# A change to a kernel

A Trainium2 kernel in raw Bass. Each change is traced through the code before it is run; then its result is given, and at the end why.

## The inputs

From the reference program:

~~~python
D_MODEL = 1024
BATCH = 1
SEQ = 256
DEPTH = 2
CHUNK = 64
N_MIXERS = 2
RMS_EPS = 1e-6
SWA_WINDOW = 128
SWA_CHUNKS = SWA_WINDOW // CHUNK
A_HEADS = 16
A_KV_HEADS = 4
A_GROUP = A_HEADS // A_KV_HEADS
A_HEAD_DIM = 64
A_Q_DIM = A_HEADS * A_HEAD_DIM
A_KV_DIM = A_KV_HEADS * A_HEAD_DIM
A_QKV_DIM = A_Q_DIM + 2 * A_KV_DIM
B_QK_HEADS = 8
B_V_HEADS = 16
B_HEAD_DIM = 128
B_QK_DIM = B_QK_HEADS * B_HEAD_DIM
B_V_DIM = B_V_HEADS * B_HEAD_DIM
B_CONV_DIM = 2 * B_QK_DIM + B_V_DIM
B_IN_DIM = B_CONV_DIM + B_V_DIM + 2 * B_V_HEADS
CONV_WIDTH = 4
D_FF_DENSE = 2816
N_EXPERTS = 8
TOP_K = 2
D_FF_EXPERT = 3584
kernel_name = 'hybrid_swa_sink_gdn_moe_trunk'
_drawn_inputs = setup_inputs
def setup_inputs(seed: int = 0) -> dict:
    key = jax.random.key(seed)
    ks = jax.random.split(key, 24)
    n_a = (DEPTH + 1) // 2
    n_b = DEPTH // 2
    f32 = jnp.float32
    def w(k, shape, fan_in):
        return jax.random.normal(k, shape, f32) * (fan_in ** -0.5)
    dt = jnp.exp(jax.random.uniform(ks[9], (n_b, B_V_HEADS), f32, np.log(1e-3), np.log(1e-1)))
    return {
        'x': jax.random.normal(ks[0], (BATCH, SEQ, D_MODEL), f32),
        'norm_g': 1.0 + 0.02 * jax.random.normal(ks[1], (DEPTH, 2, D_MODEL), f32),
        'final_norm_g': 1.0 + 0.02 * jax.random.normal(ks[2], (D_MODEL,), f32),
        'attn_w_qkv': w(ks[3], (n_a, D_MODEL, A_QKV_DIM), D_MODEL),
        'attn_b_qkv': 0.02 * jax.random.normal(ks[4], (n_a, A_QKV_DIM), f32),
        'attn_sinks': 0.5 * jax.random.normal(ks[5], (n_a, A_HEADS), f32),
        'attn_w_o': w(ks[6], (n_a, A_Q_DIM, D_MODEL), A_Q_DIM),
        'dn_w_in': w(ks[7], (n_b, D_MODEL, B_IN_DIM), D_MODEL),
        'dn_conv_w': w(ks[8], (n_b, CONV_WIDTH, B_CONV_DIM), CONV_WIDTH),
        'dn_a_log': jnp.log(jax.random.uniform(ks[10], (n_b, B_V_HEADS), f32, 1.0, 16.0)),
        'dn_dt_bias': dt + jnp.log(-jnp.expm1(-dt)),
        'dn_norm_g': 1.0 + 0.02 * jax.random.normal(ks[11], (n_b, B_HEAD_DIM), f32),
        'dn_w_o': w(ks[12], (n_b, B_V_DIM, D_MODEL), B_V_DIM),
        'ffn_w_gate': w(ks[13], (n_a, D_MODEL, D_FF_DENSE), D_MODEL),
        'ffn_w_up': w(ks[14], (n_a, D_MODEL, D_FF_DENSE), D_MODEL),
        'ffn_w_down': w(ks[15], (n_a, D_FF_DENSE, D_MODEL), D_FF_DENSE),
        'moe_w_router': w(ks[16], (n_b, D_MODEL, N_EXPERTS), D_MODEL),
        'moe_w_gate': w(ks[17], (n_b, N_EXPERTS, D_MODEL, D_FF_EXPERT), D_MODEL),
        'moe_w_up': w(ks[18], (n_b, N_EXPERTS, D_MODEL, D_FF_EXPERT), D_MODEL),
        'moe_w_down': w(ks[19], (n_b, N_EXPERTS, D_FF_EXPERT, D_MODEL), D_FF_EXPERT),
    }
def setup_inputs(seed=0):
    import zlib
    import numpy as np
    out = dict(_drawn_inputs(seed))
    spreads = {}
    factors = {}
    for name, (base, spread) in spreads.items():
        noise = np.random.default_rng([zlib.crc32(name.encode()), seed]).standard_normal(out[name].shape)
        drawn = base * np.exp(spread * noise) if base else spread * noise
        out[name] = jnp.asarray(drawn.astype(out[name].dtype))
    for name, factor in factors.items():
        out[name] = (out[name] * factor).astype(out[name].dtype)
    return out
~~~

## The kernel

This version passes the check below. Parts that the changes do not touch are left out, as marked.

~~~python
from contextlib import ExitStack
import numpy as np
import concourse.bass as bass
from concourse import mybir
ALU = mybir.AluOpType
ACT = mybir.ActivationFunctionType
F32 = mybir.dt.float32
F32R = mybir.dt.float32r
I32 = mybir.dt.int32
U32 = mybir.dt.uint32
AX_X = mybir.AxisListType.X
P = 128
SEQ = 256
TB = SEQ // P
D = 1024
KT = D // P
# ... lines 17 to 26 left out
GROUPS = 4
GH = VH // GROUPS
IN_DIM = 2 * QK_DIM + 2 * V_DIM + 2 * VH
NE = 8
# ... lines 31 to 54 left out
    at, out = 0, []
# ... lines 56 to 60 left out
def alibi():
# ... lines 62 to 64 left out
    first = a.copy()
    first[:, :, :CHUNK] = -BIG
    return np.ascontiguousarray(np.stack([first, a]).astype(np.float32).reshape(2, P, PAIRS * P))
def trunk(nc, x, norm_g, final_norm_g, w_qkv, b_qkv, sinks, w_o, w_in, conv_w, a_log, dt_bias, dn_norm_g,
# ... lines 69 to 71 left out
    bank = [psum[:, n * 512:(n + 1) * 512] for n in range(8)]
# ... lines 73 to 76 left out
    def at(name, n, kb, dt=F32, parts=P):
        return nc.alloc_sbuf_tensor_at(name, [parts, n], dt, offset=base + int(kb * KB))
# ... lines 79 to 84 left out
    X = at("X", TB * D, 112)[:, :].rearrange("p (b d) -> p b d", b=TB)
    tabs = at("tabs", 10 * P, 120)
    par = at("par", 964, 128)
    S = at("S", GH * BH, 131.875)[:, :].rearrange("p (h d) -> p h d", h=GH)
    W0 = 133.875
# ... lines 90 to 107 left out
    onhi = at("onhi", 4 * SEQ, W0 + 20, F32R)
    onlo = at("onlo", 4 * SEQ, W0 + 24, F32R)
    prj_v = at("prj_v", TB * 512, W0 + 4)[:, :].rearrange("p (b d) -> p b d", b=TB)
    attnT, wT = eight("attnT", 28), eight("wT", 32)
    cvall = at("cvall", 8 * SEQ, W0 + 36)[:, :].rearrange("p (n f) -> p n f", n=8)
# ... lines 113 to 127 left out
    h2hi = at("h2hi", TB * D, W0 + 0, F32R)[:, :].rearrange("p (b d) -> p b d", b=TB)
    h2lo = at("h2lo", TB * D, W0 + 8, F32R)[:, :].rearrange("p (b d) -> p b d", b=TB)
# ... lines 130 to 140 left out
    h2_rows = nc.dram_tensor("h2_rows", [SEQ, D], F32).ap()
    y_rows = nc.dram_tensor("y_rows", [2 * SEQ + P, D], F32).ap()
    xg_rows = at("xg", KT * SLOTS, W0 + 22)
    xg = xg_rows[:, :].rearrange("p (t k s) -> p t k s", t=TILES, k=KT)
# ... lines 145 to 148 left out
    esil = at("esil", TILES * 512, W0 + 36)[:, :].rearrange("p (t c) -> p t c", t=TILES)
    ehid = at("ehid", TILES * 256, W0 + 57)
    ehT = [at(f"ehT{n}", TILES * 256, W0 + 60 + 3 * n) for n in range(2)]
    selr = at("selr", TB * TILES * P, W0 + 54)[:, :].rearrange("p (b t s) -> p b t s", b=TB, t=TILES)
# ... lines 153 to 158 stand in the diff
    small_at = [0]
    def small(n):
        a = par[:, small_at[0]:small_at[0] + n]
        small_at[0] += n
        return a
    ms, rs = small(2), small(2)
# ... lines 165 to 167 left out
    gcol = small(4 * KT)
    ba = small(TB * 2 * VH)
    sink16 = small(HEADS)
    convw = small(P)
    convw_v = convw.rearrange("p (w t) -> p w t", w=4)
    alog, dtb = small(VH), small(VH)
# ... lines 174 to 179 stand in the diff
    topi = small(TB * NE)
    gt, e2, cnt = small(4), small(4), small(1)
    assert small_at[0] <= 964
    ranks = at("ranks", 6 * NE, 125.5)
    spare = at("spare", 512, 125.75, F32R)
    own, earlier = ranks[:, 0:3 * NE], ranks[:, 3 * NE:6 * NE]
    wba = at("wba", KT * 2 * VH, W0 + 72.0 - 1)
# ... lines 187 to 189 left out
    grow = at("grow", P, 132.875, parts=4 * KT)
    def tb_(name):
        return tabs[:, TABLE[name]:TABLE[name] + P]
    ident = tb_("ident")
    with ExitStack() as ctx:
        def sem(name):
            if name not in sems:
                sems[name] = ctx.enter_context(nc.semaphore(name))
            return sems[name]
# ... lines 199 to 202 left out
        gain_loaded = sem("gain_loaded")
# ... lines 204 to 281 left out
        STEPS = 4
# ... lines 283 to 290 left out
        LAST_BANKS = (6, 7, 0, 1, 2, 3, 4, 5)
# ... lines 292 to 311 left out
        def _(sp):
            x_rows = x[0].rearrange("(b p) d -> p b d", p=P)
            sp.dma_start(ident, tab[:, 0:P]).then_inc(ident_loaded, 16)
            sp.dma_start(X[:, :, 0:D // 2], x_rows[:, :, 0:D // 2]).then_inc(x_loaded, 16)
            sp.dma_start(grow[:, :], norm_g.rearrange("l n (k p) -> (l n k) p", p=P)).then_inc(sem("rows_loaded"), 16)
            sp.dma_start(cwrow[:, :], conv_w[0].rearrange("w (t c) -> (w t) c", c=P)).then_inc(sem("rows_loaded"), 16)
            sp.dma_start(X[:, :, D // 2:], x_rows[:, :, D // 2:]).then_inc(x_late, 16)
            def panel(n, parts, free):
                if free is not None:
                    sp.wait_ge(lo_ready, free)
# ... lines 322 to 329 left out
                for src in parts:
                    width = src.shape[2]
                    sp.dma_start(dst[:, :, at_:at_ + width], src).then_inc(landed[n % RAW], 16)
# ... lines 333 to 337 left out
            sp.dma_start(bqkv[:, :], b_qkv.partition_broadcast(P)[:, 0]).then_inc(bias_loaded, 16)
            upto(3, RAW)
            sp.dma_start(abias, ali.rearrange("n p f -> p n f")).then_inc(bias_loaded, 16)
            sp.dma_start(sink16, sinks.partition_broadcast(P)[:, 0]).then_inc(bias_loaded, 16)
            upto(RAW, P_WO)
            sp.dma_start(tabs[:, P:], tab[:, P:10 * P]).then_inc(tab_loaded, 16)
            sp.dma_start(alog, a_log.partition_broadcast(P)[:, 0]).then_inc(loads, 16)
            sp.dma_start(dtb, dt_bias.partition_broadcast(P)[:, 0]).then_inc(loads, 16)
            sp.dma_start(wr.rearrange("p (k e) -> p k e", k=KT), w_router[0].rearrange("(k p) e -> p k e", p=P)).then_inc(loads, 16)
            upto(P_WO, P_FFN + 3)
            sp.wait_ge(sem("x_ready"), 2)
            sp.dma_start(wba[:, :].rearrange("p (k n) -> p k n", k=KT),
                         w_in[:, IN_DIM - 2 * VH:].rearrange("(k p) n -> p k n", p=P)).then_inc(phase_b_params, 16)
            sp.dma_start(ngain[:, :], dn_norm_g.partition_broadcast(P)[:, 0]).then_inc(phase_b_params, 16)
            upto(P_FFN + 3, P_MOE)
            sp.wait_ge(sem("o_done"), TB * GROUPS)
            sp.dma_start(gain3[:, :], norm_g[1, 1:2, :].partition_broadcast(P)[:, 0]).then_inc(gain_loaded, 16)
            sp.dma_start(late[:, :], tab[:, 10 * P:12 * P]).then_inc(sem("late_loaded"), 16)
            def expert_panel(n, src):
                sp.dma_start(expert_slot(n)[:, :].rearrange("p (k n) -> p k n", k=src.shape[1]), src)\
                    .then_inc(landed[(n - P_MOE) % RING], 16)
            def in_rows(w, e, c, i):
                n, width = (4, 512) if c == ECH - 1 else (2, 1024)
                s_ = w[bass.ds(e, 1), :, c * 1024:c * 1024 + width].rearrange("a (p k) n -> p (a k) n", k=KT)
                return s_[:, n * i:n * i + n, :]
            down_rows = e_down.rearrange("e r n -> (e r) n")
            def head():
                for i in range(RING):
                    if i < 2:
                        sp.wait_ge(panel_used, PROJ[GROUPS - 1, 5] + 1)
                    elif i < 8:
                        sp.wait_ge(lo_ready, P_MOE - 6 + i - 2 + 1)
                    else:
                        sp.wait_ge(panel_used, P_MOE - 3 + (i - 8) // 2 + 1)
                    expert_panel(P_MOE + i, in_rows((e_gate, e_up)[i % 2], 0, i // 8, i % 8 // 2))
            def body(e, it, following):
                def panel_of(i, src):
                    sp.wait_ge(panel_used, it * EP + (B_MOE + i - RING + 1))
                    expert_panel(B_MOE + i, src)
                def gate_up(c, e_, at_, first, end):
                    for j in range(first, end):
# ... lines 379 to 396 left out
            head()
            sp.wait_ge(sem("npass_ready"), 1)
            final = last_turn(sp)
            with sp.Fori(0, final) as it:
# ... lines 401 to 407 stand in the diff
                sp.dma_start(out[0, b * P:(b + 1) * P, :], H3[:, b, :]).then_inc(sem("out_stored"), 16)
            sp.wait_ge(sem("out_stored"), 16 * TB)
        @block.gpsimd
        def _(pool):
            pool.memset(halfneg, -0.5).then_inc(sem("pool_const"), 1)
            pool.wait_ge(sem("pool_const"), 1)
            def rsqrt(dst, src, n, asked, count, scale):
                pool.wait_ge(sem(asked), count)
                pool.tensor_scalar(src, src, scale, EPS, ALU.mult, ALU.add).then_inc(sem("mean_ready"), 1)
                powers[0] += 1
                pool.wait_ge(sem("mean_ready"), powers[0])
                pool.tensor_tensor(dst, src, halfneg[:, 0:n], ALU.pow).then_inc(sem("rs_ready"), 1)
# ... lines 420 to 426 left out
            rsqrt(rs, ms, 2, "ms_ready", 1, 1.0 / D)
# ... lines 428 to 432 left out
            for m in range(1, 3):
                rsqrt(rs, ms, 2, "ms_ready", m + 1, 1.0 / D)
            pool.wait_ge(sem("x_ready"), 2)
# ... lines 436 to 455 left out
            for g in range(GROUPS):
# ... lines 457 to 477 left out
                i.then_inc(sem("zg_ready"), 1)
                if g + 1 < GROUPS:
                    pool.wait_ge(sem("dTT_psum"), 2 * (LEVELS - 1) * (g + 1))
                    spread_g(g + 1)
# ... lines 482 to 489 stand in the diff
                pool.wait_ge(sem("scatter_rows_ready"), it + 1)
                pool.wait_ge(sem("pool_const"), it * 2 + 2)
                pool.tensor_tensor(rowcol[:, 3:4], halfneg[:, 0:1], halfneg[:, 1:2], ALU.mult).then_inc(sem("pool_const"), 1)
                for t in range(TILES):
# ... lines 494 to 512 left out
            pool.dma_start(chosen, y_rows[0:2 * SEQ, :].rearrange("(k b p) d -> p k b d", b=TB, p=P)).then_inc(sem("chosen_loaded"), 16)
            rsqrt(rs, ms, 2, "ms_ready", 5, 1.0 / D)
        @block.scalar
        def _(act):
            chain = [0]
            def link(i):
                chain[0] += 1
                i.then_inc(sem("act_chain"), 1)
                act.wait_ge(sem("act_chain"), chain[0])
            def hi(n, v):
# ... lines 523 to 525 left out
                if v == 0:
                    act.copy(whi[:, PANEL // 2:PANEL], raw[:, PANEL // 2:PANEL]).then_inc(hi_ready, 1)
                    return
                act.copy(slot(whi, n, SPLIT), slot(raw, n, RAW)).then_inc(hi_ready, 1)
            hi_panels = Split(hi)
            def split_hi(norm):
                for j in range(4):
                    act.wait_ge(sem("hT_psum"), 4 * norm + j + 1)
                    for k in range(2 * j, 2 * j + 2):
                        i = act.activation(xhi[:, k * SEQ:(k + 1) * SEQ], bank[j][:, k % 2 * SEQ:(k % 2 + 1) * SEQ],
                                           ACT.Copy, scale=gcol[:, norm * KT + k:norm * KT + k + 1])
                    i.then_inc(sem("xhi_ready"), 1)
            def sum_squares():
                for b in range(TB):
                    i = act.activation(squares[:, b, :], X[:, b, :], ACT.Square, accum_out=ms[:, b:b + 1])
                i.then_inc(sem("ms_ready"), 1)
# ... lines 542 to 546 left out
            act.copy(whi[:, 0:PANEL // 2], raw[:, 0:PANEL // 2]).then_inc(sem("first_half_hi"), 1)
# ... lines 548 to 555 left out
            act.copy(vsh[HD:P, 1, :], qkv[0:HD, 1, QKV - 256:]).then_inc(sem("vsh_ready"), 1)
            hi_panels.upto(4)
            def heads_sb(f0, f1, step):
                for f in range(f0, f1, step):
                    act.wait_ge(sem("head_psum"), f + 1)
                    act.copy(head_dst(f), head_src(f)).then_inc(sem("head_sb"), 1)
# ... lines 562 to 602 left out
            act.wait_ge(sem("rs_ready"), 2)
            for c in range(FCH + 1):
                if c < FCH:
# ... lines 606 to 613 left out
                    act.copy(hhi[:, :], bank[2]).then_inc(sem("hhi_ready"), 1)
# ... lines 615 to 617 left out
            act.copy(hhi[:, 0:256], wba[:, :]).then_inc(sem("wba_hi"), 1)
            sum_squares()
            hi_panels.upto(P_IN + 2)
            act.wait_ge(sem("gates_psum"), 1)
            act.copy(hid[0:2 * VH, 0:SEQ], bank[4][0:2 * VH, 0:SEQ]).then_inc(sem("baT_ready"), 1)
            act.wait_ge(sem("rs_ready"), 3)
# ... lines 624 to 632 left out
            def gate_sums():
                act.wait_ge(sem("gates_psum"), 3)
                act.activation(egc, bank[5][:, 0:32], ACT.Exp)
                act.copy(gc, bank[5][:, 0:32]).then_inc(sem("gate_act"), 1)
# ... lines 637 to 654 left out
            def outputs_hi(g):
                for f in range(2):
                    act.wait_ge(sem("on_psum"), 2 * g + f + 1)
                    act.copy(onhi[:, f * 512:(f + 1) * 512], bank[f]).then_inc(sem("onhi_ready"), 1)
# ... lines 659 to 669 left out
            for g in range(GROUPS):
# ... lines 671 to 673 left out
                for t in range(8):
                    if t % 4 == 0:
                        act.wait_ge(sem("ch_psum"), 2 * g + t // 4 + 1)
                    act.activation(cvall[:, t, :], conv_src(t), ACT.Copy, scale=tap(g, t, 3)).then_inc(sem("tap_ready"), 1)
# ... lines 678 to 688 left out
                for b in range(TB):
                    i = act.copy(qk[:, 4 * b:4 * b + 4, :], four(4 + b))
# ... lines 691 to 698 left out
                for b in range(TB):
                    i = act.copy(qkT[:, 4 * b:4 * b + 4, :], four(b))
                i.then_inc(sem("qkT_ready"), 1)
                act.wait_ge(sem("qdT_psum"), g + 1)
                for b in range(TB):
                    i = act.copy(qdecT[:, 4 * b:4 * b + 4, :], four(4 + b))
                i.then_inc(sem("qdT_ready"), 1)
                ahead(2)
                for lv in range(1, LEVELS):
                    u = g * (LEVELS - 1) + lv - 1
                    if lv < LEVELS - 1:
                        for q in range(2):
                            act.wait_ge(*((sem("TT_ready"), 4 * (u - 1) + 2 * q + 2) if lv > 1 else (sem("TT0_ready"), 2 * g + 2)))
                            for b in range(TB):
                                n_ = slice(4 * b + 2 * q, 4 * b + 2 * q + 2)
                                i = act.copy(of_blocks(Ec[:, n_, :], lv, None), of_blocks(TT[:, n_, :], lv, 0))
                            i.then_inc(sem("Ec_ready"), 1)
                    for q in range(2):
                        act.wait_ge(sem("T_psum"), 2 * u + q + 1)
                        act.copy(Tc[:, 2 * q:2 * q + 2, :], bank[q][:, 0:256].rearrange("p (h f) -> p h f", h=2))\
# ... lines 719 to 723 left out
                for b in range(TB):
                    act.wait_ge(sem("v_psum"), g * TB + b + 1)
                    act.copy(vnew, bank[2].rearrange("p (h d) -> p h d", h=GH)).then_inc(sem("v_ready"), 1)
                    if b == 0:
                        act.wait_ge(sem("wT_psum"), g + 1)
                        for bb in range(TB):
                            i = act.copy(wT[:, 4 * bb:4 * bb + 4, :], four(4 + bb))
# ... lines 731 to 736 left out
                                           accum_out=ss8[:, 4 * b + h:4 * b + h + 1])
                    i.then_inc(sem("sq_ready"), 1)
            outputs_hi(GROUPS - 1)
            hi_panels.upto(P_MOE - 1)
# ... lines 741 to 749 stand in the diff
                act.activation(esil[64:P, :, 0:n_], src[0:64, :, 0:n_], ACT.Silu).then_inc(sem("esil_ready"), 1)
            def picked_rows(done):
                for h in range(2):
                    act.wait_ge(sem("pick_psum"), done + (h + 1))
                    act.copy(picked[:, h * 512:(h + 1) * 512], bank[6 + h]).then_inc(sem("picked_ready"), 1)
            def gathered_sb():
                for h in range(2):
                    act.wait_ge(sem("gath_psum"), h + 1)
                    rows_ = bank[6 + h].rearrange("p (k s) -> p k s", k=4)[:, :, 0:SLOTS]
                    act.copy(xg[:, :, 4 * h:4 * h + 4, :].rearrange("p t k i -> p k t i"),
                             rows_.rearrange("p k (t i) -> p k t i", t=TILES)).then_inc(sem("xg_ready"), 1)
            def output_row(used, dst, name):
                act.wait_ge(panel_used, used)
                act.copy(dst[:, 0:512], bank[3])
                act.copy(dst[:, 512:768], bank[4][:, 0:256]).then_inc(sem(name), 1)
            def body(it, last):
# ... lines 766 to 770 left out
                if last:
                    act.wait_ge(sem("selT_psum"), 1)
                    act.copy(selTr[:, 0:512], bank[6])
                    act.copy(selTr[:, 512:768], bank[7][:, 0:256]).then_inc(sem("selT_ready"), 1)
# ... lines 775 to 785 left out
            final = last_turn(act)
            with act.Fori(0, final) as it:
                body(it, False)
            body(final, True)
            act.wait_ge(panel_used, final * EP + (P_MOE + EP))
# ... lines 791 to 797 stand in the diff
        def _(dve):
            chain = [0]
            def link(i):
                chain[0] += 1
                i.then_inc(sem("dve_chain"), 1)
                dve.wait_ge(sem("dve_chain"), chain[0])
            def lo(n, v):
                if v == 0:
                    h_ = slice(0, PANEL // 2)
                    dve.wait_ge(sem("first_half_hi"), 1)
                    dve.tensor_tensor(wlo[:, h_], raw[:, h_], whi[:, h_].bitcast(F32), ALU.subtract)\
# ... lines 809 to 811 left out
                    dve.tensor_tensor(wlo[:, h_], raw[:, h_], whi[:, h_].bitcast(F32), ALU.subtract).then_inc(lo_ready, 1)
                    return
                dve.wait_ge(hi_ready, v + 1)
                dve.tensor_tensor(slot(wlo, n, SPLIT), slot(raw, n, RAW), slot(whi, n, SPLIT).bitcast(F32),
                                  ALU.subtract).then_inc(lo_ready, 1)
            lo_panels = Split(lo)
            def split_lo(norm):
                for j in range(4):
                    dve.wait_ge(sem("xhi_ready"), 4 * norm + j + 1)
                    for k in range(2 * j, 2 * j + 2):
                        s_ = slice(k * SEQ, (k + 1) * SEQ)
                        i = dve.scalar_tensor_tensor(out=xlo[:, s_], in0=bank[j][:, k % 2 * SEQ:(k % 2 + 1) * SEQ],
                                                     scalar=gcol[:, norm * KT + k:norm * KT + k + 1],
                                                     in1=xhi[:, s_].bitcast(F32), op0=ALU.mult, op1=ALU.subtract)
                    i.then_inc(sem("xlo_ready"), 1)
            def add_y(used, nth):
                for h in range(2):
                    dve.wait_ge(*((panel_used, used) if h else (sem("half_rows"), nth)))
                    for b in range(TB):
                        s_ = X[:, b, h * 512:(h + 1) * 512]
                        i = dve.tensor_tensor(s_, s_, bank[4 + 2 * b + h], ALU.add)
                    i.then_inc(sem("x_ready"), 1)
            dve.memset(spare[:, :].bitcast(F32), 0.0).then_inc(sem("spare_ready"), 1)
            dve.memset(sa[:, 0:1], 0.0).then_inc(sem("warm_ready"), 1)
# ... lines 836 to 838 left out
            dve.tensor_copy(convw, bank[4][:, 4 * KT:4 * KT + P])
            dve.tensor_copy(gcol, bank[4][:, 0:4 * KT]).then_inc(sem("gcol_ready"), 1)
            dve.wait_ge(sem("gcol_ready"), 1)
            split_lo(0)
            for c in range(3):
                lo_panels.upto(min(2 * c + 3, P_WO))
                dve.wait_ge(panel_used, 2 * c + 2)
                dve.wait_ge(sem("rs_ready"), 1)
# ... lines 847 to 860 left out
            def largest(n):
# ... lines 862 to 871 left out
                dve.tensor_tensor(es[n], sink8, mx[n], ALU.subtract).then_inc(sem("max_ready"), 1)
# ... lines 873 to 907 left out
            for c in range(FCH + 1):
                if c < FCH:
# ... lines 910 to 912 left out
                    for b in range(TB):
                        s_ = slice(b * 256, b * 256 + 256)
                        i = dve.scalar_tensor_tensor(out=hid[:, s_], in0=bank[b][:, 256:512], scalar=rs[:, b:b + 1],
# ... lines 916 to 919 left out
                    dve.tensor_tensor(hlo[:, :], bank[2], hhi[:, :].bitcast(F32), ALU.subtract)\
# ... lines 921 to 925 left out
            dve.tensor_tensor(hlo[:, 0:256], wba[:, :], hhi[:, 0:256].bitcast(F32), ALU.subtract).then_inc(sem("wba_lo"), 1)
            lo_panels.upto(P_IN + 2)
            dve.wait_ge(sem("gates_psum"), 2)
            dve.wait_ge(sem("rs_ready"), 3)
            for b in range(TB):
                i = dve.tensor_scalar(ba[:, b * 32:(b + 1) * 32], bank[4][:, SEQ + b * 32:SEQ + (b + 1) * 32], rs[:, b:b + 1], None, ALU.mult)
# ... lines 932 to 937 left out
            dve.tensor_scalar(beta, beta, 1.0, None, ALU.add)
            link(dve.tensor_tensor(two(sa), a2, twice(dtb), ALU.add))
            dve.reciprocal(beta, beta)
            link(dve.tensor_scalar(sb_, sa, -1.0, None, ALU.mult))
            dve.tensor_tensor(sb_, sa, sb_, ALU.max).then_inc(sem("gate_dve"), 1)
            dve.wait_ge(sem("gate_act"), 2)
            link(dve.scalar_tensor_tensor(out=sb_, in0=sa, scalar=0.0, in1=sb_, op0=ALU.max, op1=ALU.add))
# ... lines 945 to 949 left out
            dve.tensor_tensor(etail, bank[5][:, 32:64], gc, ALU.subtract).then_inc(sem("gate_dve"), 1)
            dve.wait_ge(sem("gate_act"), 4)
            lo_panels.upto(P_IN + 6)
            dve.wait_ge(tab_loaded, 16)
            dve.wait_ge(loads, 48)
# ... lines 955 to 960 stand in the diff
                    i = dve.tensor_scalar(prj_v[:, b, :], bank[6 + b], rs[:, b:b + 1], None, ALU.mult)
                i.then_inc(sem("prj_v_ready"), 1)
            def outputs_lo(g):
                for f in range(2):
                    dve.wait_ge(sem("onhi_ready"), 2 * g + f + 1)
                    s_ = slice(f * 512, (f + 1) * 512)
                    dve.tensor_tensor(onlo[:, s_], bank[f], onhi[:, s_].bitcast(F32), ALU.subtract).then_inc(sem("onlo_ready"), 1)
            def add_outputs(g, h, first_bank):
                dve.wait_ge(panel_used, WO[g, h] + 1)
                for b in range(TB):
                    s_ = X[:, b, h * 512:(h + 1) * 512]
                    i = dve.tensor_tensor(s_, s_, bank[first_bank(b, h)], ALU.add)
                return i
            def add_second_outputs(g, b):
                dve.wait_ge(*((panel_used, WO[g, 1] + 1) if b else (sem("block0_psum"), OUT_BLOCK0[g])))
                s_ = X[:, b, 512:]
                dve.tensor_tensor(s_, s_, bank[6 + b], ALU.add).then_inc(sem("outputs_added"), 1)
            def conv_taps(g, half):
                for w in (2, 1, 0):
                    s_ = 3 - w
                    for t in range(4 * half, 4 * half + 4):
                        if w == 2:
                            dve.wait_ge(sem("tap_ready"), 8 * g + t // 2 * 2 + 2)
                        i = dve.scalar_tensor_tensor(out=cvall[:, t, s_:], in0=conv_src(t)[:, 0:SEQ - s_],
                                                     scalar=tap(g, t, w), in1=cvall[:, t, s_:], op0=ALU.mult, op1=ALU.add)
# ... lines 986 to 989 left out
            for g in range(GROUPS):
# ... lines 991 to 999 left out
                dve.tensor_reduce(ss8, qkT, AX_X, ALU.add).then_inc(sem("qk_sums"), 1)
                dve.wait_ge(sem("R_psum"), g + 1)
                for b in range(TB):
                    col = gc[:, b * VH + g * GH:b * VH + g * GH + GH].unsqueeze(2).broadcast_to([P, GH, P])
                    i = dve.tensor_tensor(E[:, 4 * b:4 * b + 4, :], bank[b].rearrange("p (n f) -> p n f", n=4), col, ALU.subtract)
# ... lines 1005 to 1008 left out
                dve.wait_ge(sem("rs_ready"), 3 + 3 * g + 1)
# ... lines 1010 to 1042 left out
                for b in range(TB):
                    dve.wait_ge(sem("TT0_psum"), 2 * g + b + 1)
                    dve.tensor_tensor(TT[:, 4 * b:4 * b + 4, :], eye, bank[b].rearrange("p (n f) -> p n f", n=4), ALU.subtract)\
                        .then_inc(sem("TT0_ready"), 1)
                ahead(2)
                for lv in range(1, LEVELS):
# ... lines 1049 to 1060 left out
                    for q in range(2):
                        dve.wait_ge(sem("dTT_psum"), 2 * u + q + 1)
                        for b in range(TB):
                            d_ = of_blocks(bank[2 + 2 * b + q][:, 0:128].rearrange("p (h f) -> p h f", h=2), lv, None)
                            t_ = of_blocks(TT[:, 4 * b + 2 * q:4 * b + 2 * q + 2, :], lv, 1)
                            dve.tensor_tensor(t_, t_, d_, ALU.subtract).then_inc(sem("TT_ready"), 1)
# ... lines 1067 to 1070 left out
                for b in range(TB):
# ... lines 1072 to 1074 left out
                    elif g + 1 < GROUPS:
                        projected_v(g + 1)
                        ahead(9)
                    dve.wait_ge(sem("rs_ready"), 3 + 3 * g + 2 + b)
# ... lines 1079 to 1084 left out
            outputs_lo(GROUPS - 1)
            lo_panels.upto(P_MOE - 1)
            for h in range(2):
                add_outputs(GROUPS - 1, h, lambda b, h: 4 + 2 * b + h).then_inc(sem("x_ready"), 1)
            dve.wait_ge(sem("x_ready"), 6)
            for b in range(TB):
# ... lines 1091 to 1103 stand in the diff
                eT = ehT[0 if even else 1]
                dve.wait_ge(sem("esil_ready"), u + 1)
                if earlier_:
                    dve.wait_ge(sem("ehT_ready"), u)
                for s in range(2):
# ... lines 1109 to 1121 left out
            def select_last(turn):
                for b in range(TB):
                    for t in range(TILES):
                        i = dve.tensor_scalar(selr[:, b, t, :], iota32, float(TILE * t), pos[:, b, bass.ds(turn, 1)],
                                              ALU.add, ALU.is_equal)
                i.then_inc(sem("selr_ready"), 1)
            def add_chosen():
                dve.wait_ge(sem("chosen_loaded"), 16)
                for k in range(2):
                    for b in range(TB):
                        i = dve.scalar_tensor_tensor(out=X[:, b, :], in0=chosen[:, k, b, :], scalar=gt[:, 2 * k + b:2 * k + b + 1],
                                                     in1=X[:, b, :], op0=ALU.mult, op1=ALU.add)
                    link(i)
            def body(it, last):
# ... lines 1136 to 1148 left out
                if not last:
                    dve.wait_ge(sem("rows_gathered"), it * 16 * TILES + 16 * TILES + 16)
                    for t in range(TILES):
                        i = dve.transpose(xg[:, t, :, :], picked[:, t * 256:(t + 1) * 256].rearrange("p (j k) -> p k j", k=KT))
                    i.then_inc(sem("xg_ready"), 2)
                if last:
                    add_chosen()
                    return
                hidden(it * ECH + 4, True, True)
            def next_turn_rows(count, numbers):
# ... lines 1159 to 1168 stand in the diff
            link(i)
            for b in range(TB):
                i = dve.max_index(topu[:, b * NE:(b + 1) * NE], top[:, b * NE:(b + 1) * NE], lg[:, b * NE:(b + 1) * NE])
            link(i)
# ... lines 1173 to 1175 left out
            for b in range(TB):
                dve.tensor_scalar(oh1[:, b * NE:(b + 1) * NE], tb_("iota")[:, 0:NE], i3[:, b, 0:1], None, ALU.is_equal)
                i = dve.tensor_scalar(oh2[:, b * NE:(b + 1) * NE], tb_("iota")[:, 0:NE], i3[:, b, 1:2], None, ALU.is_equal)
            link(i)
            msk = own[:, 0:TB * NE]
            dve.tensor_tensor(earlier[:, NE:2 * NE], oh1[:, 0:NE], oh2[:, 0:NE], ALU.add)
            link(dve.tensor_tensor(msk, oh1, oh2, ALU.add))
# ... lines 1183 to 1196 stand in the diff
            dve.tensor_scalar(tmp8[:, 0:1], cnt, 2.0 * SLOTS + 0.5, 1.0, ALU.is_gt, ALU.mult)
            link(dve.tensor_scalar(cnt, cnt, float(SLOTS) + 0.5, 1.0, ALU.is_gt, ALU.mult))
            link(dve.tensor_tensor(cnt, cnt, tmp8[:, 0:1], ALU.add))
            link(dve.tensor_copy(npass[:, :], cnt))
# ... lines 1201 to 1204 left out
            link(dve.scalar_tensor_tensor(out=pos32, in0=over1, scalar=-float(TILE), in1=pos, op0=ALU.mult, op1=ALU.add))
            link(dve.scalar_tensor_tensor(out=pos32, in0=over2, scalar=-float(TILE), in1=pos32, op0=ALU.mult, op1=ALU.add))
            select32(0)
            link(dve.tensor_reduce(rowcol[:, 2:3], tb_("tri"), AX_X, ALU.add))
            for b in range(TB):
                i = dve.tensor_scalar(rowcol[:, b:b + 1], rowcol[:, 2:3], -1.0, 128.0 + b * P, ALU.mult, ALU.add)
            link(i)
            for b in range(TB):
                i = dve.tensor_scalar(dest[:, b, 0:NE], oh2[:, b * NE:(b + 1) * NE], float(SEQ), rowcol[:, b:b + 1], ALU.mult, ALU.add)
            link(i)
            for p in range(1, PASSES):
                i = dve.tensor_copy(dest[:, :, p * NE:(p + 1) * NE], dest[:, :, 0:NE])
            link(i)
            link(dve.scalar_tensor_tensor(out=dest, in0=dest, scalar=-2.0 * SEQ, in1=pos[:, :, 0:TURNS],
                                          op0=ALU.add, op1=ALU.subtract))
# ... lines 1220 to 1224 left out
            for t, rows_ in lists:
                i = dve.tensor_tensor(tilerow[:, :, :, t], rows_, tilerow[:, :, :, t + 1], ALU.subtract)
            link(i)
            for t, rows_ in lists:
                i = dve.tensor_tensor(tilerow[:, :, :, t + 1], tilerow[:, :, :, t + 1], tilerow[:, :, :, t + 2], ALU.subtract)
# ... lines 1230 to 1233 left out
            link(dve.tensor_scalar(gt[:, 0:2], e2[:, 0:2], 1.0, None, ALU.add))
            link(dve.reciprocal(gt[:, 0:2], gt[:, 0:2]))
            link(dve.tensor_tensor(gt[:, 2:4], gt[:, 0:2], e2[:, 0:2], ALU.mult))
            for b in range(TB):
                e_ = slice(b * NE + NE - 1, b * NE + NE)
                i = dve.tensor_scalar(cmb[:, b:b + 1], oh1[:, e_], gt[:, b:b + 1], None, ALU.mult)
            link(i)
            for b in range(TB):
                e_ = slice(b * NE + NE - 1, b * NE + NE)
                i = dve.scalar_tensor_tensor(out=cmb[:, b:b + 1], in0=oh2[:, e_], scalar=gt[:, 2 + b:3 + b], in1=cmb[:, b:b + 1],
                                             op0=ALU.mult, op1=ALU.add)
# ... lines 1245 to 1254 left out
            for b in range(TB):
                for h in range(2):
                    dve.wait_ge(sem("last_comb_psum"), 2 * b + h + 1)
                    first = LAST_BANKS[4 * b + 2 * h]
                    y_ = psum[:, first * 512:(first + 2) * 512].rearrange("p (q c) -> p q c", q=2)[:, :, 0:256]
                    s_ = X[:, b, h * 512:(h + 1) * 512].rearrange("p (q c) -> p q c", q=2)
                    dve.scalar_tensor_tensor(out=s_, in0=y_, scalar=cmb[:, b:b + 1], in1=s_,
                                             op0=ALU.mult, op1=ALU.add).then_inc(sem("last_added"), 1)
# ... lines 1263 to 1265 left out
            dve.tensor_copy(ms[:, 1:2], ms[:, 1:2]).then_inc(sem("ms_ready"), 1)
            dve.wait_ge(gain_loaded, 32)
            dve.tensor_tensor(H3[:, 0, :], X[:, 0, :], gain3[:, :], ALU.mult).then_inc(sem("gained"), 1)
            dve.wait_ge(sem("rs_ready"), 5 + 3 * GROUPS)
# ... lines 1270 to 1272 left out
        def _(pe):
# ... lines 1274 to 1330 left out
                        pe.wait_ge(sem("x_ready"), 2 * (norm - 1) + j // 2 + 1)
# ... lines 1332 to 1337 left out
            def keep_clock(count, o_):
                for _ in range(count):
                    pe.matmul(o_, spare[:, 0:P], spare[:, :], start=True, stop=True)
# ... lines 1341 to 1345 left out
            pe.transpose(bank[4][:, 4 * KT:4 * KT + P], cwrow[:, :], ident).then_inc(sem("rows_psum"), 1)
# ... lines 1347 to 1441 left out
            def beta_decay():
# ... lines 1443 to 1450 left out
                i.then_inc(sem("gates_psum"), 1)
            def beta_decay_T():
# ... lines 1453 to 1456 left out
                i.then_inc(sem("gates_psum"), 1)
            def gate_sums():
# ... lines 1459 to 1462 left out
                i.then_inc(sem("gates_psum"), 1)
# ... lines 1464 to 1525 left out
            for g in range(GROUPS):
                done = [0]
                def fill_to(count):
                    while done[0] < count:
                        k, first = divmod(done[0], STEPS)
# ... lines 1531 to 1674 left out
            pe.wait_ge(sem("outputs_added"), 3 * (GROUPS - 1))
            keep_clock(14, bank[6])
            outputs_T(GROUPS - 1)
            keep_clock(4, bank[6])
            pe.wait_ge(sem("onlo_ready"), 2 * GROUPS)
# ... lines 1680 to 1694 stand in the diff
            keep_clock(8, bank[1])
            pe.wait_ge(sem("h2lo_ready"), TB)
            def token_tile(first, t, q, width):
                at_ = t * width
                return bank[first + at_ // 512][TILE * q:TILE * (q + 1), at_ % 512:at_ % 512 + width]
            def gate_up(n0, done, first, end, wide_=True, first_bank=0):
                k_, n_ = (2, 512) if wide_ else (4, 256)
                for i in range(first // 2, end // 2):
# ... lines 1703 to 1706 left out
                    for k in range(k_):
                        kt = k_ * i + k
                        for t in range(TILES):
                            for q in range(4):
                                last = pe.matmul(bank[first_bank + t][TILE * q:TILE * (q + 1), 0:n_].rearrange("p (s c) -> p s c", s=2),
                                                 xg[:, t, kt, :], w[q // 2][:, k, :, q % 2, :],
                                                 start=kt == 0, stop=kt == KT - 1)
                    last.then_inc(panel_used, 2)
            def down(n0, done, u, even, m0, m1, wide_, first, last):
                pe.wait_ge(sem("ehT_ready"), u + 1)
                eT = ehT[0 if even else 1]
                for m in range(m0, m1):
# ... lines 1719 to 1721 left out
                    for k in range(2):
                        for t in range(TILES):
                            h_ = (t * (8 if wide_ else 4) + 2 * m + k) * TILE
                            for q in range(4):
                                at_ = k * 1024 + q * 256
                                i = pe.matmul(token_tile(3, t, q, 256), eT[:, h_:h_ + TILE], w[:, at_:at_ + 256],
                                              start=first and m == 0 and k == 0 and t % 2 == 0, stop=last and m == m1 - 1 and k == 1, skip_group_check=t % 2 == 1)
# ... lines 1729 to 1736 left out
            def pick(tokens):
                pe.wait_ge(sem("sel_ready"), tokens + 1)
                for h in range(2):
                    s_ = slice(h * 512, (h + 1) * 512)
                    for b in range(TB):
                        pe.matmul(bank[6 + h], sel[:, b, :], h2hi[:, b, s_], start=b == 0, stop=False)
                        i = pe.matmul(bank[6 + h], sel[:, b, :], h2lo[:, b, s_], start=False, stop=b == TB - 1)
# ... lines 1744 to 1823 left out
        return nc.dram_tensor(name, a.shape, mybir.dt.from_np(a.dtype), kind="ExternalInput").ap()
# ... lines 1825 to 1833 left out
~~~

## The check

Each version is built for the chip and then run in the instruction-level simulator with its race detector on. The run must end, and the outputs must be finite and agree with the reference within bounds. A version can fail by a data race, a semaphore race, a deadlock, NaN or inf, wrong values, a read of memory that it has not written, or a refusal by the build. The simulator fills memory that was never written with NaN and refuses most reads of bytes that still belong to an earlier tile.

## Change 1, to the kernel above

~~~diff
--- before.py
+++ after.py
@@ -153,6 +153,7 @@
     selTr = at("selTr", TB * TILES * P, W0 + 66)
     late = at("late", 2 * P, W0 + 70)
     iota32, dump = late[:, 0:P], late[:, P:P + 2 * TILES]
+    partial = at("partial", SEQ, W0 + 57)[:, :]
     hTf = at("hTf", KT * SEQ, W0 + 34)[:, :].rearrange("p (k t) -> p k t", k=KT)
     gain3 = at("gain3", D, W0 + 42)
     H3 = at("H3", TB * D, W0 + 46)[:, :].rearrange("p (b d) -> p b d", b=TB)
@@ -174,6 +175,7 @@
     wr = small(KT * NE)
     g32, beta, gc, egc, ebeta, etail, sa, sb_ = (small(2 * VH) for _ in range(8))
     r8, ss8 = small(8), small(8)
+    own_rows = sa[:, 0:NE]
     lg, top, oh1, oh2, tmp8 = (small(TB * NE) for _ in range(5))
     pos = small(TB * (TURNS + 1)).rearrange("p (b e) -> p b e", b=TB)
     cmb = small(TB)
@@ -401,7 +403,7 @@
                 e, following = sp.snap(it % NE), sp.snap((it + 1) % NE)
                 body(e, it, following)
             body(NE - 1, final, None)
-            sp.wait_ge(sem("h2_ready"), TB)
+            sp.wait_ge(sem("h2_ready"), 1)
             sp.dma_start(gain3[:, :], final_norm_g.rearrange("(a d) -> a d", a=1).partition_broadcast(P)[:, 0]).then_inc(gain_loaded, 16)
             for b in range(TB):
                 sp.wait_ge(sem("h_block0_ready" if b == 0 else "h_block1_ready"), 1)
@@ -482,8 +484,10 @@
                 for b in range(TB):
                     rsqrt(r8[:, 4 * b:4 * b + 4], ss8[:, 4 * b:4 * b + 4], 4, "sq_ready", 2 * g + 1 + b, 1.0 / BH)
             rsqrt(rs, ms, 2, "ms_ready", 4, 1.0 / D)
-            pool.wait_ge(sem("h2_ready"), TB)
+            pool.wait_ge(sem("h2_ready"), 1)
+            pool.wait_ge(sem("h2hi_ready"), 1)
             pool.dma_start(h2_rows.rearrange("(b p) d -> p b d", p=P), H3).then_inc(sem("rows_gathered"), 16)
+            pool.tensor_tensor(h2lo[:, 0, :], H3[:, 0, :], h2hi[:, 0, :].bitcast(F32), ALU.subtract).then_inc(sem("h2lo_ready"), 1)
             pool.wait_ge(sem("rows_gathered"), 16)
             def body(it, last):
                 pool.wait_ge(sem("yrow_ready"), it + 1)
@@ -741,9 +745,14 @@
             for j in range(4):
                 act.wait_ge(sem("hT_psum"), 13 + j)
                 act.copy(hTf[:, 2 * j:2 * j + 2, :], bank[j].rearrange("p (k t) -> p k t", k=2)).then_inc(sem("hTf_ready"), 1)
-            for b in range(TB):
-                act.wait_ge(sem("h2_ready"), b + 1)
-                act.copy(h2hi[:, b, :], H3[:, b, :]).then_inc(sem("h2hi_ready"), 1)
+            act.wait_ge(sem("gates_psum"), 4)
+            act.copy(partial, bank[6][:, 0:SEQ]).then_inc(sem("partial_ready"), 1)
+            act.wait_ge(sem("gained"), 1)
+            act.wait_ge(sem("rs_ready"), 4 + 3 * GROUPS)
+            link(act.activation(H3[:, 0, :], H3[:, 0, :], ACT.Copy, scale=rs[:, 0:1]))
+            act.copy(h2hi[:, 0, :], H3[:, 0, :]).then_inc(sem("h2hi_ready"), 1)
+            act.wait_ge(sem("h2_ready"), 1)
+            act.copy(h2hi[:, 1, :], H3[:, 1, :]).then_inc(sem("h2hi_ready"), 1)
             def silu(used, wide_, src=products):
                 n_ = 512 if wide_ else 256
                 act.wait_ge(panel_used, used)
@@ -791,7 +800,7 @@
             act.copy(ylast[:, 0:512], bank[3]).then_inc(sem("ylast_ready"), 1)
             act.wait_ge(sem("last_added"), 2)
             act.activation(squares[:, 0, :], X[:, 0, :], ACT.Square, accum_out=ms[:, 0:1]).then_inc(sem("last_square_ready"), 1)
-            act.wait_ge(sem("gained"), 1)
+            act.wait_ge(sem("gained"), 2)
             act.wait_ge(sem("rs_ready"), 5 + 3 * GROUPS)
             act.activation(H3[:, 0, :], H3[:, 0, :], ACT.Copy, scale=rs[:, 0:1]).then_inc(sem("h_block0_ready"), 1)
         @block.vector
@@ -955,6 +964,9 @@
             w3 = wr.rearrange("p (k e) -> p k e", k=KT)
             dve.tensor_tensor(w3, w3, gcol[:, 3 * KT:4 * KT].unsqueeze(2).broadcast_to([P, KT, NE]), ALU.mult)
             dve.memset(ranks[:, :], 0.0).then_inc(sem("router_ready"), 1)
+            link(dve.tensor_tensor(own_rows, ident[:, 0:NE], ident[:, 32:32 + NE], ALU.add))
+            link(dve.tensor_tensor(own_rows, own_rows, ident[:, 96 - NE:96], ALU.add))
+            dve.tensor_tensor(own_rows, own_rows, ident[:, P - NE:], ALU.add).then_inc(sem("router_ready"), 1)
             def projected_v(g):
                 dve.wait_ge(panel_used, PROJ[g, 3] + 1)
                 for b in range(TB):
@@ -1091,13 +1103,11 @@
                 i = dve.tensor_tensor_reduce(H3[:, b, :], X[:, b, :], X[:, b, :], 1.0, 0.0, ALU.mult, ALU.add, ms[:, b:b + 1])
             i.then_inc(sem("ms_ready"), 1)
             dve.wait_ge(gain_loaded, 16)
+            dve.wait_ge(sem("ms_ready"), 4)
+            dve.tensor_tensor(H3[:, 0, :], X[:, 0, :], gain3[:, :], ALU.mult).then_inc(sem("gained"), 1)
             dve.wait_ge(sem("rs_ready"), 4 + 3 * GROUPS)
-            for b in range(TB):
-                dve.scalar_tensor_tensor(out=H3[:, b, :], in0=X[:, b, :], scalar=rs[:, b:b + 1], in1=gain3[:, :],
-                                         op0=ALU.mult, op1=ALU.mult).then_inc(sem("h2_ready"), 1)
-            def h2_low(b):
-                dve.wait_ge(sem("h2hi_ready"), b + 1)
-                dve.tensor_tensor(h2lo[:, b, :], H3[:, b, :], h2hi[:, b, :].bitcast(F32), ALU.subtract).then_inc(sem("h2lo_ready"), 1)
+            dve.scalar_tensor_tensor(out=H3[:, 1, :], in0=X[:, 1, :], scalar=rs[:, 1:2], in1=gain3[:, :],
+                                     op0=ALU.mult, op1=ALU.mult).then_inc(sem("h2_ready"), 1)
             def hidden(u, even, wide_, earlier_=True, src=products):
                 k_, n_ = (8, 512) if wide_ else (4, 256)
                 by_row = lambda t, s: t[64:P, :, s * n_ // 2:(s + 1) * n_ // 2].rearrange("p t (j k) -> p t k j", k=k_)
@@ -1159,10 +1169,8 @@
                 dve.wait_ge(sem("numbers_psum"), count)
                 return dve.scalar_tensor_tensor(out=next_rows[:, :], in0=numbers[:, 0:2 * TILES], scalar=4.0, in1=dump,
                                                 op0=ALU.mult, op1=ALU.add)
-            dve.wait_ge(sem("gates_psum"), 4)
-            for b in range(TB):
-                i = dve.tensor_copy(lg[:, b * NE:(b + 1) * NE], bank[6 + b][:, 0:NE])
-            link(i)
+            dve.wait_ge(sem("gates_psum"), 5)
+            link(dve.tensor_copy(lg, bank[7][:, 0:TB * NE]))
             topu = topi.bitcast(U32)
             for b in range(TB):
                 i = dve.max(top[:, b * NE:(b + 1) * NE], lg[:, b * NE:(b + 1) * NE])
@@ -1183,14 +1191,14 @@
             dve.tensor_tensor(earlier[:, 2 * NE:], own[:, 0:NE], own[:, NE:2 * NE], ALU.add).then_inc(sem("masks_ready"), 1)
             link(dve.tensor_tensor(e2[:, 0:2], t3[:, :, 1], t3[:, :, 0], ALU.subtract))
             dve.tensor_tensor(e2[:, 0:2], e2[:, 0:2], rs, ALU.mult).then_inc(sem("route_dve"), 1)
-            h2_low(0)
-            dve.wait_ge(sem("gates_psum"), 5)
+            dve.wait_ge(sem("h2hi_ready"), 2)
+            dve.tensor_tensor(h2lo[:, 1, :], H3[:, 1, :], h2hi[:, 1, :].bitcast(F32), ALU.subtract).then_inc(sem("h2lo_ready"), 1)
+            dve.wait_ge(sem("gates_psum"), 6)
             by_block = lambda t: t.rearrange("p (b e) -> p b e", b=TB)
             dve.tensor_reduce(cnt, bank[0][:, 2 * NE:3 * NE], AX_X, ALU.max)
             link(dve.tensor_tensor(pos[:, :, 0:NE], by_block(bank[0][:, 0:TB * NE]), by_block(msk), ALU.mult))
             link(dve.tensor_scalar(pos[:, :, 0:NE], pos[:, :, 0:NE], -1.0, None, ALU.add))
             select(0).then_inc(sem("sel_ready"), 1)
-            h2_low(1)
             for p in range(1, PASSES):
                 dve.tensor_scalar(pos[:, :, p * NE:(p + 1) * NE], pos[:, :, 0:NE], -float(p * SLOTS), None, ALU.add)
             dve.tensor_scalar(pos[:, :, TURNS:], pos[:, :, 0:1], -float(PASSES * SLOTS), None, ALU.add)
@@ -1680,15 +1688,20 @@
             for i in range(4):
                 output(GROUPS - 1, i, bank[4 + 2 * (i % 2) + i // 2])
             transposed(X, 3)
-            pe.wait_ge(sem("router_ready"), 1)
+            pe.wait_ge(sem("router_ready"), 2)
             for k in range(KT):
                 if k % 2 == 0:
                     pe.wait_ge(sem("hTf_ready"), k // 2 + 1)
-                for b in range(TB):
-                    i = pe.matmul(bank[6 + b][:, 0:NE], hTf[:, k, b * P:(b + 1) * P], wr[:, k * NE:(k + 1) * NE],
-                                  start=k == 0, stop=k == KT - 1)
+                first = k * NE - (32 - NE if k >= KT // 2 else 0)
+                i = pe.matmul(bank[6][32 * (k // 2):32 * (k // 2) + 32, 0:SEQ], wr[:, first:first + 32], hTf[:, k, :],
+                              start=k % 2 == 0, stop=k % 2 == 1)
             i.then_inc(sem("gates_psum"), 1)
-            keep_clock(13, bank[1])
+            keep_clock(2, bank[1])
+            pe.wait_ge(sem("partial_ready"), 1)
+            for b in range(TB):
+                i = pe.matmul(bank[7][:, b * NE:(b + 1) * NE], partial[:, b * P:(b + 1) * P], own_rows, start=True, stop=True)
+            i.then_inc(sem("gates_psum"), 1)
+            keep_clock(14, bank[1])
             pe.wait_ge(sem("masks_ready"), 1)
             pe.matmul(bank[0][:, 0:3 * NE], tb_("tri"), own, start=True, stop=False)
             pe.matmul(bank[0][:, 0:3 * NE], tb_("ones"), earlier, start=False, stop=True).then_inc(sem("gates_psum"), 1)
~~~

### Trace

1. Hunks in order.
- New `partial`, 256 fp32 = 1 KiB at W0+57, the address of `ehid`.
- `own_rows` aliases `sa[:, 0:8]`.
- SP waits `h2_ready` 1 instead of 2 before reloading `gain3`.
- Pool waits `h2_ready` 1 and `h2hi_ready` 1, stores H3, and computes `h2lo[:, 0]` with an `h2lo_ready` increment.
- ACT copies bank 6 to `partial`, scales H3 block 0 by `rs`, and makes both `h2hi` blocks.
- ACT's final wait on `gained` goes from 1 to 2.
- DVE builds `own_rows` and gives a second `router_ready`.
- DVE makes H3 block 0 without `rs` (`gained`) and block 1 with it (`h2_ready`).
- `lg` is read from bank 7 after `gates_psum` 5. `h2lo` block 1 comes after `h2hi_ready` 2, and the ranks wait becomes 6.
- PE makes router partial sums in four quadrants of bank 6, then two matmuls into bank 7.

2. Router slices, with NE=8 and KT=8. `first = k * NE - (32 - NE if k >= KT // 2 else 0)` gives 0, 8, 16, 24 for k=0..3 and 8, 16, 24, 32 for k=4..7. The 32-wide slices end at 56 and at 64, and `wr` is 64 wide, so all are in bounds. Expert columns k*8 fall at offset 0 for k<4 and at offset 24 for k>=4. The output partitions are 32*(k//2), so the useful rows are 0..7, 32..39, 88..95 and 120..127.

3. Does `own_rows` match? It adds `ident[:, 0:8]`, `ident[:, 32:40]`, `ident[:, 88:96]` and `ident[:, 120:128]`. Entry (p, e) is 1 for p = e, 32+e, 88+e and 120+e. Those are the useful rows. Then `partial[:, b*P:(b+1)*P].T @ own_rows` is [tokens, experts] summed over the four pairs of k. All 128 rows of `partial` come from matmuls with written weights, so unused rows are finite and multiply zero.

4. Accumulation flags. Each quadrant has start at even k and stop at odd k. The Trainium skill's PSUM page says `first_mm` clears the bank over the quadrants written, so k=2 clears quadrant 1 and leaves quadrant 0 alone. In bank 7 both matmuls use start=True over disjoint columns. The second clears bits, not data, and nothing accumulates later onto the first. Output starts of 0/32/64/96 are legal column tiles, and 256 fp32 columns fit a bank.

5. Are banks 6 and 7 free? `output(GROUPS - 1, ...)` used banks 4..7. DVE's `add_outputs` raises `x_ready` to 6, and `transposed(X, 3)` waits 2*2+1+1 = 6 for j=2,3 before the router. Bank 7 is next read by DVE after `gates_psum` 5 and rewritten only by picks or later work behind `sel_ready`, which DVE gives after that read. `keep_clock` writes bank 1, whose `hTf` copy ended before `hTf_ready` 4, awaited at k=6. No collision there.

6. `gates_psum` count: beta_decay 1, beta_decay_T 2, gate_sums 3, router 4, logits 5, ranks 6. ACT waits 4 and DVE waits 5 then 6. `own_rows` is awaited by `router_ready` 2, whose increments are both from DVE. No count is off.

7. `own_rows` bytes. `sa` is last visibly read in the softplus `scalar_tensor_tensor`, which is linked, before the new writes. The three writes are ordered by two `link` calls. `ident` was loaded before PE's transposes that feed `rows_psum` and then `gcol`, so DVE comes behind that load, although its exact wait is left out. Whether omitted group-loop lines reuse `sa` as scratch is not printed, and no printed line does.

8. `partial` bytes, W0+57..58. `H3` ends at 54, `selr` spans 54..57 and `ehT` starts at 60, so only `ehid` overlaps among the printed MoE buffers. `ehid` is written in `hidden` after `esil_ready`, far behind `gates_psum` 5, by which PE has read `partial`. Phase-B buffers at that address are left out, but ACT writes after `gates_psum` 4, which follows PE's and DVE's group work through `x_ready` 6.

9. H3 block 0. DVE's reduce writes H3 as scratch, then `dve.wait_ge(sem("ms_ready"), 4)` closes the write-after-write. The `tensor_tensor` raises `gained` to 1, ACT waits for it and for `rs_ready` 4+12 = 16, scales in place, and `link` separates the `h2hi` copy. The value is X*gain*rs, as before. DVE does not touch block 0 again until the last norm, after `h2hi_ready` 2.

10. Removing one `h2_ready` increment: could a reader start early? SP reloads `gain3` after `h2_ready` 1, raised by the block 1 instruction, which follows block 0's read on DVE's strict FIFO. Pool needs both H3 blocks: block 1 through `h2_ready` 1, block 0 through `h2hi_ready` 1, which ACT raises after its linked scaling. The DMA source is complete.

11. Pool's subtract is SBUF only, so the ban on PSUM does not apply. It runs beside a DMA that also only reads H3. `h2lo_ready` now comes from two engines, but PE waits for TB=2, the total, so order does not matter. DVE's block 1 write is disjoint from Pool's block 0 write. PE then sees both `h2hi` blocks through Pool's wait of 1 and DVE's wait of 2.

12. Can the waits form a cycle? ACT does the `hTf` copies and waits for PE's router. The router needs `router_ready` from long before, and `hTf_ready`. ACT then gives `partial_ready`, and PE goes on to logits. ACT needs `gained` and `rs_ready`, given by DVE and Pool before DVE waits on `gates_psum` 5. ACT waits `h2_ready` 1, also before that. DVE's `h2hi_ready` 2 therefore arrives, `sel_ready` and `gates_psum` 6 follow, and PE gets `masks_ready` from before DVE's `h2hi_ready` wait. No cycle.

13. End phase. The second `gained` comes after `gain_loaded` 32, and ACT waits 2, so the first increment cannot satisfy it. The `link` counters are Python counts and absorb the added links. `rs` is rewritten by Pool at `ms_ready` 5, well after ACT's scaling.

14. Weighing. No printed line yields a fault. The riskiest new access is the in-place scaling of H3 block 0, shared by DVE, ACT, Pool and a DMA. It is closed by `pool.wait_ge(sem("h2hi_ready"), 1)` with ACT's `link` and the `gained` wait. The remaining doubt is hidden reuse of `sa` or of W0+57. The forecast is a pass.

Verdict before the run: it passes the check (chance of passing: 86 in 100).

### Result

The version passed the check. It also gave the right result on a Trainium2 chip.

## Why change 1 passed

A near version failed with a data race:

~~~text
RaceCondition: Single-core race (core 0)
WRITE(H3_147) without proper synchronization with prior op WRITE(H3_147) which is DVE instruction #570, but this WRITE is only synchronized with DVE instructions through #569.
Prior Instruction I-3102 : DVE TENSOR_TENSOR_REDUCE wait:S[x_ready]>=6 out=[dt.float32@H3_147_set:[[2048, 128], [1, 1024]], dt.float32@par_70_set:[[964, 128], [1, 1]]] in=[dt.float32@X_68_set:[[2048, 128], [1, 1024]], dt.float32@X_68_set:[[2048, 128], [1, 1024]], 0, 1] isa_opcode=174 verify=True op_name=TENSOR_TENSOR_REDUCE rd1_en=True subdim=0 shape=CustomDveShape.TTSS imm2=0.0 row=1 perf_max=0 stateful=False 
[cut]
~~~

From that version to this one:

~~~diff
--- before.py
+++ after.py
@@ -1104,4 +1104,5 @@
             i.then_inc(sem("ms_ready"), 1)
             dve.wait_ge(gain_loaded, 16)
+            dve.wait_ge(sem("ms_ready"), 4)
             dve.tensor_tensor(H3[:, 0, :], X[:, 0, :], gain3[:, :], ALU.mult).then_inc(sem("gained"), 1)
             dve.wait_ge(sem("rs_ready"), 4 + 3 * GROUPS)
~~~

The easiest place to break was H3 block 0. `dve.tensor_tensor_reduce(H3[:, b, :], ...)` writes its product there. The next write to that block used to come after `dve.wait_ge(sem("rs_ready"), 4 + 3 * GROUPS)`. Pool raises that semaphore only after waiting for `ms_ready` 4, so the old order was protected through Pool.

The change moves the block 0 product with `gain3` ahead of that wait. `dve.wait_ge(sem("ms_ready"), 4)` replaces the lost protection: the fourth increment hangs on the block 1 reduce, the later of the two.

The near version lacks exactly this line. Its message reports WRITE against WRITE on H3, with prior instruction I-3102, a DVE TENSOR_TENSOR_REDUCE that carries `x_ready>=6`, hence the block 0 reduce. It was #570, and synchronization reached only #569. The later write is cut off, but the one added line stands directly before the `gained` multiply, the next printed write to that block. The deciding rule comes from the message: being earlier on DVE does not count as synchronization for a second DVE write to the same bytes. The Trainium skill's VectorE page measures the same need for a read after a write and gives no measurement for two writes.

Onward, `gained` and `rs_ready` 16 order ACT's in-place scaling, `link` orders its copy, and `h2hi_ready` 1 orders Pool's DMA and subtract.

The trace in hindsight. Step 9 decided it: it quoted `dve.wait_ge(sem("ms_ready"), 4)` as closing the write-after-write between the reduce and the new product, and the near version's race confirms that. Step 14 names the same buffer but lists only the later waits, not this one. The recounts hold: useful rows 0..7, 32..39, 88..95 and 120..127; slices ending at 56 and 64; `gates_psum` reaching 6; `rs_ready` 4+12 = 16. Steps 7 and 8 rested partly on left-out lines about reuse of `sa` and of the bytes at W0+57; the passing run met no race there in the simulator, and the chip run gave the right result.

To carry over. When a DVE write is moved ahead of a wait, check whether that wait also ordered it, through another engine, after an earlier DVE write to the same bytes; if so, a wait that proves the earlier write complete (here on the increment of the later reduce) or an explicit drain must stand before it.
